# A change to a kernel

A Trainium2 kernel in raw Bass. Each change is traced through the code before it is run; then its result is given, and at the end why.

## The inputs

From the reference program:

~~~python
D_MODEL = 1024
BATCH = 1
SEQ = 1024
DEPTH = 2
PLE_DIM = 256
N_HEADS_DIFF = 4
DIFF_HEAD_DIM = 128
DIFF_HALF = DIFF_HEAD_DIM // 2
N_HEADS_FOX = 4
FOX_HEAD_DIM = 128
DIFF_W = N_HEADS_DIFF * DIFF_HEAD_DIM
FOX_W = N_HEADS_FOX * FOX_HEAD_DIM
MIX_W_EVEN = DIFF_W + FOX_W
EVEN_IN = 3 * DIFF_W + 3 * FOX_W + N_HEADS_FOX
Q_BLOCK = 128
GLA_HEADS = 4
GLA_DK = (D_MODEL // 2) // GLA_HEADS
GLA_DV = D_MODEL // GLA_HEADS
GLA_LOWRANK = 16
GLA_GATE_NORM = 16.0
GLA_CHUNK = 64
MIX_W_ODD = GLA_HEADS * GLA_DV
ODD_IN = 2 * GLA_HEADS * GLA_DK + 2 * GLA_HEADS * GLA_DV + GLA_LOWRANK
D_FF = 4 * D_MODEL
EPS = 1e-6
N_EVEN = (DEPTH + 1) // 2
N_ODD = DEPTH // 2
kernel_name = "hybrid_diff_fox_gla_trunk"
_drawn_inputs = setup_inputs
def setup_inputs(seed: int = 0) -> dict:
    key = jax.random.key(seed)
    ks = jax.random.split(key, 32)
    def nrm(k, shape, scale):
        return jax.random.normal(k, shape, jnp.float32) * scale
    def gain(k, shape):
        return 1.0 + 0.02 * jax.random.normal(k, shape, jnp.float32)
    return {
        "x": nrm(ks[0], (BATCH, SEQ, D_MODEL), 1.0),
        "p": nrm(ks[1], (DEPTH, BATCH, SEQ, PLE_DIM), 1.0),
        "norm_mix": gain(ks[2], (DEPTH, D_MODEL)),
        "norm_mlp": gain(ks[3], (DEPTH, D_MODEL)),
        "norm_ple": gain(ks[4], (DEPTH, D_MODEL)),
        "norm_final": gain(ks[5], (D_MODEL,)),
        "even_w_in": nrm(ks[6], (N_EVEN, D_MODEL, EVEN_IN), D_MODEL ** -0.5),
        "even_b_f": jax.random.uniform(ks[7], (N_EVEN, N_HEADS_FOX), jnp.float32, 1.0, 4.0),
        "lam_q1": nrm(ks[8], (N_EVEN, DIFF_HALF), 0.1),
        "lam_k1": nrm(ks[9], (N_EVEN, DIFF_HALF), 0.1),
        "lam_q2": nrm(ks[10], (N_EVEN, DIFF_HALF), 0.1),
        "lam_k2": nrm(ks[11], (N_EVEN, DIFF_HALF), 0.1),
        "diff_subln": gain(ks[12], (N_EVEN, DIFF_HEAD_DIM)),
        "even_w_o": nrm(ks[13], (N_EVEN, MIX_W_EVEN, D_MODEL), MIX_W_EVEN ** -0.5),
        "odd_w_in": nrm(ks[14], (N_ODD, D_MODEL, ODD_IN), D_MODEL ** -0.5),
        "odd_w_gk": nrm(ks[15], (N_ODD, GLA_LOWRANK, GLA_HEADS * GLA_DK), GLA_LOWRANK ** -0.5),
        "odd_b_gk": nrm(ks[16], (N_ODD, GLA_HEADS * GLA_DK), 0.1),
        "gla_onorm": gain(ks[17], (N_ODD, GLA_DV)),
        "odd_w_o": nrm(ks[18], (N_ODD, MIX_W_ODD, D_MODEL), MIX_W_ODD ** -0.5),
        "w_up": nrm(ks[19], (DEPTH, D_MODEL, D_FF), D_MODEL ** -0.5),
        "w_down": nrm(ks[20], (DEPTH, D_FF, D_MODEL), D_FF ** -0.5),
        "w_ple_gate": nrm(ks[21], (DEPTH, D_MODEL, D_MODEL), D_MODEL ** -0.5),
        "w_ple_proj": nrm(ks[22], (DEPTH, PLE_DIM, D_MODEL), PLE_DIM ** -0.5),
    }
def setup_inputs(seed=0):
    import zlib
    import numpy as np
    out = dict(_drawn_inputs(seed))
    spreads = {}
    factors = {'norm_ple': 49.634,
     'norm_final': 7.282,
     'lam_k1': 8.0,
     'lam_q2': 8.0,
     'diff_subln': 5.114,
     'odd_b_gk': 3.101,
     'gla_onorm': 30.901,
     'norm_mlp': 2.786}
    for name, (base, spread) in spreads.items():
        noise = np.random.default_rng([zlib.crc32(name.encode()), seed]).standard_normal(out[name].shape)
        drawn = base * np.exp(spread * noise) if base else spread * noise
        out[name] = __import__('jax').numpy.asarray(drawn.astype(out[name].dtype))
    for name, factor in factors.items():
        out[name] = (out[name] * factor).astype(out[name].dtype)
    return out
~~~

## The kernel

This version passes the check below. Parts that the changes do not touch are left out, as marked.

~~~python
from contextlib import ExitStack
import concourse.bass as bass
from concourse import mybir
from concourse.alu_op_type import AluOpType as ALU
F32 = mybir.dt.float32
F32R = mybir.dt.float32r
I32 = mybir.dt.int32
ACT = mybir.ActivationFunctionType
AX = mybir.AxisListType.X
ds = bass.ds
P = 128
D = 1024
SEQ = 1024
KT = D // P
HALF = SEQ // 2
NQT = SEQ // P
# ... lines 17 to 20 left out
DIFF_HEADS = 4
GLA_HEADS = 4
DK = 128
DV = 256
LOWRANK = 16
LEVELS = 7
# ... lines 27 to 29 left out
LAM_INIT = 0.8 - 0.6 * 1.0
# ... lines 31 to 58 left out
class Idx:
    def __init__(self, c, terms=()):
        self.c, self.terms = c, tuple(terms)
    def __add__(self, n):
        if isinstance(n, Idx):
            return Idx(self.c + n.c, self.terms + n.terms)
        return Idx(self.c + n, self.terms)
    def times(self, m):
        return Idx(self.c * m, [(k * m, r) for k, r in self.terms])
    def half(self):
        return Idx(self.c // 2, [(k // 2, r) for k, r in self.terms])
    @property
    def parity(self):
        assert all(k % 2 == 0 for k, _ in self.terms)
        return self.c % 2
    def at(self, add=0):
        v = self.c + add
        for k, r in self.terms:
            v = r * k + v
        return v
    def cols(self, n, scale=None, add=0):
        s = self.times(n if scale is None else scale)
        return ds(s.at(add), n)
class Chain:
    def __init__(self, eng, sem):
        self.eng, self.sem, self.base, self.n = eng, sem, Idx(0), 0
    def link(self, ins):
        self.n += 1
        ins.then_inc(self.sem, 1)
        self.eng.wait_ge(self.sem, self.base.at(self.n))
    def enter(self, reg, steps, start=0):
# ... lines 90 to 111 left out
def build_trunk(nc, x_t, p_t, panels, gains, b_f, lam_vec, g_sub, w_gk, b_gk, g_on, out_t):
    m_dram = nc.dram_tensor("level_masks", [P, 8 * P], F32, kind="Internal").ap()
    h_dram = nc.dram_tensor("h_spill", [KT, P, SEQ], F32, kind="Internal").ap()
    ctx = ExitStack()
    with ctx:
# ... lines 117 to 125 left out
        def sb(name, shape, dt=F32):
            return ctx.enter_context(nc.sbuf_tensor(name, shape, dt))
        def sem(name):
            return ctx.enter_context(nc.semaphore(name))
# ... lines 130 to 133 left out
        a_hi, a_lo, p_raw, pp = m["a_hi"], m["a_lo"], m["p_raw"], m["pp"]
# ... lines 135 to 147 left out
        v_t, c_row, q_raw, k_raw, lmask_built = m["v_t"], m["c_row"], m["q_raw"], m["k_raw"], m["lmask_built"]
        o_raw1, dec, lev, att = m["o_raw1"], m["dec"], m["lev"], m["att"]
# ... lines 150 to 158 left out
        h, prob = m["h"], m["prob"]
        q_hi, q_lo, k_hi, k_lo, v_hi, v_lo = (m[n] for n in ("q_hi", "q_lo", "k_hi", "k_lo", "v_hi", "v_lo"))
        q_t, k_t, vg_t, v_tok, b_cum, lmask = (m[n] for n in ("q_t", "k_t", "vg_t", "v_tok", "b_cum", "lmask"))
        wraw = sb("wraw", [P, 2, KT, P])
        whi = sb("whi", [P, 2, KT, P], F32R)
        wlo = sb("wlo", [P, 2, KT, P], F32R)
        rstd = sb("rstd", [P, SEQ])
        sumsq = sb("sumsq", [P, 2, HALF])
        m = overlay([("zt", [P, 2, HALF], F32), ("zs", [P, 2, HALF], F32)],
                    [("cm_hi", [P, SEQ], F32R), ("cm_lo", [P, SEQ], F32R)])
        zt, zs, cm_hi, cm_lo = m["zt"], m["zs"], m["cm_hi"], m["cm_lo"]
        ones = sb("ones", [P, P])
        ident = sb("ident", [P, P])
        ident_r = sb("ident_r", [P, P], F32R)
        mask_f = zt[:, 0, 0:P]
        mask_r = sb("mask_r", [P, P], F32R)
        negones_r = sb("negones_r", [DIFF_HEADS, P], F32R)
        gcol = sb("gcol", [P, 7 * KT])
        colc = sb("colc", [P, 64])
# ... lines 178 to 184 stand in the diff
        LAM1, LAM2 = 18, 19
        NEG, L, RL = 20, 24, 28
        C2 = 32
        EB = 40
        EPSC = 60
        MARK = 50
        gemm_ps = ctx.enter_context(nc.psum_tensor("gemm_ps", [P, 2, HALF], F32))
        s_ps = ctx.enter_context(nc.psum_tensor("s_ps", [P, 2, SEQ], F32))
        to_ps = ctx.enter_context(nc.psum_tensor("to_ps", [P, SEQ], F32))
        w_loaded = [sem("w_loaded0"), sem("w_loaded1")]
        w_hi_ready, w_lo_ready = sem("w_hi_ready"), sem("w_lo_ready")
        unit_ready, unit_free = sem("unit_ready"), sem("unit_free")
        x_hi_ready, x_lo_ready = sem("x_hi_ready"), sem("x_lo_ready")
# ... lines 198 to 204 stand in the diff
        vt_ready, v_hi_ready, v_lo_ready = sem("vt_ready"), sem("v_hi_ready"), sem("v_lo_ready")
        scores_ready, negmax_ready, exp_ready, w_ready = (sem("scores_ready"), sem("negmax_ready"),
                                                          sem("exp_ready"), sem("weights_ready"))
        coef_ready, scaled_ready = sem("coef_ready"), sem("scaled_ready")
        masks_stored, masks_loaded = sem("masks_stored"), sem("masks_loaded")
        tr_ready, tr_hi, tr_lo = sem("tr_ready"), sem("tr_hi"), sem("tr_lo")
        pv_ready, o_evacuated = sem("pv_ready"), sem("o_evacuated")
        sub_sq, sub_sum, sub_ms, sub_root, sub_done = (sem("sub_sq"), sem("sub_sum"), sem("sub_ms"),
                                                       sem("sub_root"), sem("sub_done"))
        fl_ready, fl_log = sem("fl_ready"), sem("fl_log")
        cm_hi_ready, cm_lo_ready = sem("cm_hi_ready"), sem("cm_lo_ready")
        h_loaded = [sem("h_loaded0"), sem("h_loaded1")]
        h_spilled, p_loaded, out_stored = sem("h_spilled"), sem("p_loaded"), sem("out_stored")
        p_hi_ready, p_lo_ready = sem("p_hi_ready"), sem("p_lo_ready")
        sig_ready, h_ready, final_ready, o_gated = sem("sig_ready"), sem("h_ready"), sem("final_ready"), sem("o_gated")
        gk_w, gk_sum, gk_in, gk_log = sem("gk_w"), sem("gk_sum"), sem("gk_in"), sem("gk_log")
        vtok_sum, vtok_ready = sem("vtok_sum"), sem("vtok_ready")
        dec_in, dec_exp, lev_ready, lev_sum, lev_done = (sem("dec_in"), sem("dec_exp"), sem("lev_ready"),
# ... lines 223 to 234 stand in the diff
            return slice(half * HALF, (half + 1) * HALF)
        @block.sync
        def _(sp):
            def load_panel(p):
                if not (isinstance(p.at(), int) and p.at() < 2):
                    sp.wait_ge(w_lo_ready, p.at(-1))
                sp.dma_start(wraw[:, p.parity].rearrange("p k m -> p (k m)"),
                             panels[p.cols(1)].rearrange("a p n -> p (a n)")).then_inc(w_loaded[p.parity], 16)
            def load_panels(first, count):
# ... lines 244 to 246 left out
                with sp.Fori(0, count // 2) as i:
                    for s in range(2):
                        load_panel(Idx(first + s, [(2, i)]))
            for layer, st in enumerate(PLAN):
# ... lines 251 to 256 left out
                def wo_and_residual(o, first):
                    for s in range(2):
                        load_panel(o + (st["wo"] + s))
                    if first:
                        sp.wait_ge(x_lo_ready, st["x_o"] + 16)
                        if layer == 1:
                            sp.wait_ge(h_spilled, 16 * KT)
                    src = x_t if layer == 0 else h_dram
                    for s in range(2):
                        if not (first and layer == 0):
                            sp.wait_ge(h_loaded[s], (o.half() + 4 * layer).times(16).at())
                        sp.dma_start(h[:, (o + s).cols(1)].rearrange("p a n -> p (a n)"),
                                     src[(o + s).cols(1)].rearrange("a p n -> p (a n)")).then_inc(h_loaded[s], 16)
# ... lines 270 to 278 left out
        def _(pe):
            def product(out, hi_w, lo_w, hi_x, lo_x, start, stop):
                nc.tensor.matmul(out, hi_w, hi_x, start=start, stop=False, skip_group_check=True)
                nc.tensor.matmul(out, hi_w, lo_x, start=False, stop=False, skip_group_check=True)
                return nc.tensor.matmul(out, lo_w, hi_x, start=False, stop=stop, skip_group_check=True)
            def norm_sums(n):
                pe.wait_ge(sq_added, 16 * (n + 1))
                for half in range(2):
                    nc.tensor.matmul(s_ps[:, 0, half_cols(half)], ones[:], sumsq[:, half], start=True,
                                     stop=True).then_inc(norm_sum, 1)
            def unit(p, half, hi, lo, x_base=None, k_order=range(KT), part=None):
# ... lines 290 to 295 left out
                for n, k in enumerate(k_order):
# ... lines 297 to 300 left out
                    last = product(gemm_ps[:, half], whi[:, s, k], wlo[:, s, k],
# ... lines 302 to 304 left out
            def panel(p, hi, lo, x_base=None, norm=None, k_order=range(KT)):
                for half in range(2):
                    unit(p, half, hi, lo, x_base, k_order)
                    if norm is not None and half == 0:
                        norm_sums(norm)
# ... lines 310 to 326 left out
            def attention(hd, diff, share):
# ... lines 328 to 344 left out
                def transposes(i, done, between):
                    pe.wait_ge(w_ready, hd.times(NQT).at(i + 1))
                    for g in range(GROUPS[i]):
# ... lines 348 to 353 left out
                        for j in range(4 * g, min(4 * g + 4, i + 1)):
                            last = nc.tensor.transpose(to_ps[:, (j - 4 * g) * P:(j - 4 * g + 1) * P],
                                                       prob[:, 1 if diff else i % 2, j * P:(j + 1) * P], ident[:])
                        last.then_inc(tr_ready, 1)
                def values(c):
                    pe.wait_ge(tr_lo, hd.times(GROUPS_HEAD).at(sum(GROUPS[:2 * c + 2])))
                    pe.wait_ge(o_evacuated, hd.times(4).at(c + 1))
                    for j in range(2 * c + 2):
                        q0 = P if j == 2 * c + 1 else 0
                        last = product(to_ps[:, HALF + q0:HALF + 256], v_hi[:, j], v_lo[:, j],
# ... lines 364 to 373 left out
                for t in range(NQT):
                    last = nc.tensor.transpose(to_ps[:, t * P:(t + 1) * P], v_t[:, t * P:(t + 1) * P], ident[:])
                last.then_inc(vt_ready, 1)
                fill(1)
                for i in range(NQT):
# ... lines 379 to 390 left out
                    if not diff and i == 1:
                        pe.wait_ge(sub_sq, hd.at(1 - SUB_LAG))
                        for half in range(2):
                            last = nc.tensor.matmul(s_ps[:, half, HALF:SEQ], ones[:], v_t[:, half_cols(half)],
                                                    start=True, stop=True)
                        last.then_inc(sub_sum, 1)
# ... lines 397 to 399 left out
            def gk_sums(hd):
                pe.wait_ge(gk_w, hd.at(1))
                for half in range(2):
                    last = nc.tensor.matmul(to_ps[:, half_cols(half)], wgk_h[:], gl_t[0:LOWRANK, half_cols(half)],
                                            start=True, stop=True)
                last.then_inc(gk_sum, 1)
            def gla_head(hd, share, first, v_panel, following):
                fill = filler(share, first)
                pe.wait_ge(unit_free, v_panel.times(2).at(2))
                if share.units != 8:
                    pe.wait_ge(on_ms, hd.at())
                for t in range(2):
                    for c in range(NQT):
                        last = nc.tensor.transpose(s_ps[:, t, c * P:(c + 1) * P], vg_t[:, t, c * P:(c + 1) * P], ident[:])
                last.then_inc(vtok_sum, 1)
                fill(0)
                pe.wait_ge(vtok_ready, hd.at(1))
                for lv in range(LEVELS + 1):
                    n = hd.times(LEVELS + 1)
                    if lv < LEVELS:
                        pe.wait_ge(lev_ready, hd.times(LEVELS).at(lv + 1))
                    if lv >= 2:
# ... lines 422 to 429 stand in the diff
                pe.wait_ge(ktok_in, hd.at(1))
                for c in range(NQT):
                    cs = slice(c * P, (c + 1) * P)
                    last = nc.tensor.transpose(to_ps[:, cs], k_dec[:, cs], ident[:])
                last.then_inc(ktok_sum, 1)
                fill(10)
                pe.wait_ge(ktok_ready, hd.at(1))
                pe.wait_ge(lev_done, hd.times(LEVELS + 1).at(LEVELS + 1))
                for c in range(NQT):
                    cs = slice(c * P, (c + 1) * P)
                    if c >= 1:
                        pe.wait_ge(st_ready, hd.times(NQT - 1).at(c))
                    if c < NQT - 1:
                        nc.tensor.matmul(to_ps[:, 0:DV], k_tok[:, cs], v_tok[:, c], start=True,
# ... lines 444 to 446 left out
                    for t in range(2):
                        out = s_ps[:, c % 2, t * P:(t + 1) * P]
                        last = nc.tensor.matmul(out, v_tok[:, c, t * P:(t + 1) * P], att[:, cs], start=True,
                                                stop=(c == 0))
                        if c >= 1:
                            last = nc.tensor.matmul(out, state_c(c - 1)[:, t * P:(t + 1) * P], q_dec[:, cs],
                                                    start=False, stop=True)
                    last.then_inc(gla_o, 1)
                    fill(11 + c)
# ... lines 456 to 466 stand in the diff
                st = PLAN[layer]
                stage(Idx(st["wo"]), KT, a_hi, a_lo, Idx(st["x_o"]), k_order=O_ORDER if layer == 0 else range(KT))
                def ff_chunk(c, first):
                    p = c.times(2 * KT) + st["mlp"]
                    if first:
                        stage(p, KT, b_hi, b_lo, Idx(st["x_mlp"]), st["norm"] + 1)
                    else:
                        stage(p, KT, b_hi, b_lo)
                    stage(p + KT, KT, a_hi, a_lo, c.times(16) + st["x_hid"])
                ff_chunk(Idx(0), True)
                with pe.Fori(1, CHUNKS) as c:
                    ff_chunk(Idx(0, [(1, c)]), False)
                panel(Idx(st["gate"]), b_hi, b_lo, Idx(st["x_ple"]), st["norm"] + 2)
                for j in range(4):
                    p = st["ple"] + j
                    s = p % 2
                    pe.wait_ge(w_lo_ready, p + 1)
                    if j == 0:
                        pe.wait_ge(p_lo_ready, layer + 1)
                        pe.wait_ge(norm_ms, 2 * (st["norm"] + 3))
                    half = j // 2
                    wh = whi[:, s].rearrange("p k m -> p (k m)")
                    wl = wlo[:, s].rearrange("p k m -> p (k m)")
                    for e in range(2):
                        pe.wait_ge(unit_free, 2 * p + e - 1)
                        for b in range(2):
                            for k in range(2):
                                o = k * HALF + (2 * e + b) * P
                                last = product(s_ps[:, e, half_cols(b)], wh[:, o:o + P], wl[:, o:o + P],
                                               a_hi[:, 4 + k, half_cols(half)], a_hi[:, 6 + k, half_cols(half)],
                                               k == 0, k == 1)
                        last.then_inc(unit_ready, 1)
                panel(Idx(st["gate"] + 5), b_hi, b_lo)
# ... lines 500 to 509 stand in the diff
                    attention(Idx(e, [(2, i)]), True, ATT_SHARE)
            for hd in range(DIFF_HEADS, HEADS):
                attention(Idx(hd), False, ATT_SHARE if hd < HEADS - 1 else NO_SHARE)
            rest_of_layer(0)
            st = PLAN[1]
            panel(Idx(st["mix"]), a_hi, a_lo, Idx(st["x_mix"]), st["norm"])
            gk_sums(Idx(0))
            p = Idx(st["heads"])
            for j in range(4):
                panel(p + j, a_hi, a_lo)
            gla_head(Idx(0), GLA_SHARE[8], p + 4, p + 1, True)
            with pe.Fori(1, GLA_HEADS - 1) as i:
                hd = Idx(0, [(1, i)])
                gla_head(hd, GLA_SHARE[12], hd.times(6) + (st["heads"] + 2), hd.times(6) + (st["heads"] - 1), True)
            gla_head(Idx(3), GLA_SHARE[4], Idx(st["heads"] + 20), Idx(st["heads"] + 17), False)
            for j in range(2):
                panel(Idx(st["heads"] + 22 + j), a_hi, a_lo)
            rest_of_layer(1)
            norm_sums(6)
# ... lines 529 to 535 stand in the diff
            gp.dma_start(colc[:, GON:GON + 2], g_on).then_inc(const_loaded, 16)
            gp.dma_start(wgk_all[:], w_gk).then_inc(const_loaded, 16)
            gp.dma_start(lam_in, lam_vec.rearrange("a n -> (a n)").partition_broadcast(P)).then_inc(const_loaded, 16)
            steps.link(nc.gpsimd.memset(ident[:], 0.0))
            steps.link(nc.gpsimd.affine_select(out=ident[:], in_=ident[:], compare_op=ALU.not_equal, fill=1.0,
                                               base=0, pattern=[[-1, P]], channel_multiplier=1))
            steps.link(nc.gpsimd.memset(mask_f, 0.0))
            nc.gpsimd.affine_select(out=mask_f, in_=mask_f, compare_op=ALU.is_ge, fill=MASKED,
                                    base=0, pattern=[[-1, P]], channel_multiplier=1).then_inc(gp_const, 1)
            def add_squares(n, o, half):
                a = o.times(2) + (16 * n + half)
                gp.wait_ge(sq_ready, a.at(1))
                return a
            def tile_squares(n, o, first):
                for half in range(2):
                    a = add_squares(n, o, half)
                    if first:
                        if n >= 1:
                            gp.wait_ge(norm_sum, 2 * n)
                        nc.gpsimd.tensor_copy(sumsq[:, half], zs[:, half]).then_inc(sq_added, 1)
                    else:
                        gp.wait_ge(sq_added, a.at(-1))
                        nc.gpsimd.tensor_tensor(sumsq[:, half], sumsq[:, half], zs[:, half],
                                                ALU.add).then_inc(sq_added, 1)
# ... lines 560 to 568 left out
            for lv in range(LEVELS):
                half_block = 64 >> lv
                v = lmask_built[:, lv].rearrange("p (b n) -> p b n", n=2 * half_block)
                nb = P // (2 * half_block)
                steps.link(nc.gpsimd.memset(v, 1.0))
                steps.link(nc.gpsimd.memset(v[:, :, 0:half_block], 0.0))
                steps.link(nc.gpsimd.affine_select(out=v, in_=v, compare_op=ALU.is_ge, fill=0.0, base=0,
                                                   pattern=[[-2 * half_block, nb], [0, 2 * half_block]],
                                                   channel_multiplier=1))
                steps.link(nc.gpsimd.affine_select(out=v, in_=v, compare_op=ALU.is_ge, fill=0.0,
                                                   base=half_block - 1,
                                                   pattern=[[2 * half_block, nb], [0, 2 * half_block]],
                                                   channel_multiplier=-1))
            steps.link(nc.gpsimd.tensor_copy(lmask_built[:, LEVELS], ident[:]))
            gp.dma_start(m_dram, lmask_built[:].rearrange("p a n -> p (a n)")).then_inc(masks_stored, 16)
            for layer, st in enumerate(PLAN):
                if layer == 1:
                    gp.wait_ge(h_spilled, 16 * KT)
# ... lines 587 to 592 stand in the diff
                gp.dma_start(p_raw[:], p_t[layer].rearrange("k p n -> p k n")).then_inc(p_loaded, 16)
                def spill(o):
                    gp.wait_ge(h_ready, o.times(2).at(2))
                    gp.dma_start(h_dram[o.cols(1)].rearrange("a p n -> p (a n)"),
                                 h[:, o.cols(1)].rearrange("p a n -> p (a n)")).then_inc(h_spilled, 16)
                all_squares(st["norm"] + 3, spill if layer == 0 else None)
        @block.scalar
        def _(act):
            steps = Chain(act, a_step)
            A = nc.scalar.activation
            eps = colc[:, EPSC:EPSC + 1]
            def w_hi(p):
                if p.at() is not None and isinstance(p.at(), int) and p.at() >= PANELS:
                    return
                act.wait_ge(w_loaded[p.parity], p.half().times(16).at(16))
                if not (isinstance(p.at(), int) and p.at() < 2):
                    act.wait_ge(unit_ready, p.times(2).at(-2))
                A(whi[:, p.parity], wraw[:, p.parity], ACT.Copy).then_inc(w_hi_ready, 1)
            def finish(n, o, half, next_hi):
                a = o.times(2) + (16 * n + half)
                src = h[:, o.cols(1), half_cols(half)].rearrange("p a n -> p (a n)")
                if not (isinstance(a.at(), int) and a.at() < 2):
                    act.wait_ge(sq_added, a.at(-1))
                A(zs[:, half], src, ACT.Square).then_inc(sq_ready, 1)
                if next_hi is not None:
                    A(next_hi[:, o.cols(1), half_cols(half)].rearrange("p a n -> p (a n)"), src, ACT.Copy,
                      scale=gcol[:, o.cols(1, add=KT * n)]).then_inc(x_hi_ready, 1)
            def norm_root_of(n):
                for half in range(2):
                    act.wait_ge(norm_sum, 2 * n + half + 1)
                    r = rstd[:, half_cols(half)]
                    A(r, s_ps[:, 0, half_cols(half)], ACT.Ln, scale=1.0 / D, bias=eps).then_inc(norm_ms, 1)
# ... lines 625 to 635 left out
            def split_qk(hd):
                act.wait_ge(unit_free, hd.times(6).at(6))
                A(q_hi[:], q_raw[:], ACT.Copy).then_inc(qk_hi_ready, 1)
                A(k_hi[:], k_raw[:], ACT.Copy).then_inc(qk_hi_ready, 1)
# ... lines 640 to 709 left out
            def log_sigmoid_part(x, t):
                steps.link(A(t, x, ACT.Abs))
                steps.link(A(t, t, ACT.Exp, scale=-1.0))
                return A(t, t, ACT.Ln, bias=colc[0:x.shape[0], ONE:ONE + 1])
# ... lines 714 to 720 left out
            def gla_head(hd, share, first, following):
# ... lines 722 to 728 left out
                for t in range(2):
                    last = A(v_tok[:, :, t * P:(t + 1) * P], s_ps[:, t].rearrange("p (c n) -> p c n", n=P), ACT.Copy)
# ... lines 731 to 746 left out
                for t, dst in enumerate((dec, lev)):
                    last = A(dst[:], o_raw1[:, (hd.times(2) + t).cols(1)].rearrange("p a n -> p (a n)"), ACT.Square)
# ... lines 749 to 761 left out
            def rest_of_layer(layer):
# ... lines 763 to 795 left out
                def sigmoid(p, o, half):
                    act.wait_ge(unit_free, p.times(2).at(half + 1))
                    act.wait_ge(sq_added, (o.times(2) + (16 * (st["norm"] + 3) + half)).at(-1))
                    A(zs[:, half], zt[:, half], ACT.Sigmoid).then_inc(sig_ready, 1)
# ... lines 800 to 802 left out
                def gate(o):
# ... lines 804 to 807 left out
                    w_hi(p + 2)
                act.wait_ge(p_loaded, 16 * (layer + 1))
                A(a_hi[:, 4:6], p_raw[:], ACT.Copy).then_inc(p_hi_ready, 1)
                for half in range(2):
                    sigmoid(Idx(st["gate"]), Idx(0), half)
                for j in range(5):
                    w_hi(Idx(st["gate"] + 2 + j))
                for half in range(2):
                    finish_gated(Idx(0), half)
                gate(Idx(1))
                with act.Fori(1, KT // 2 - 1) as i:
                    for s in range(2):
                        gate(Idx(s, [(2, i)]))
                for o in (KT - 2, KT - 1):
                    gate(Idx(o))
# ... lines 823 to 847 stand in the diff
            split_gates(Idx(DIFF_HEADS))
            for hd in range(DIFF_HEADS, HEADS):
                attention(Idx(hd), False, ATT_SHARE if hd < HEADS - 1 else NO_SHARE, hd < HEADS - 1)
            rest_of_layer(0)
            st = PLAN[1]
            w_hi(Idx(st["mix"] + 2))
            gk_logs(Idx(0))
            for j in range(4):
                w_hi(Idx(st["heads"] + 2 + j))
            gla_head(Idx(0), GLA_SHARE[8], Idx(st["heads"] + 4), True)
            with act.Fori(1, GLA_HEADS - 1) as i:
# ... lines 859 to 861 left out
                steps.leave(GLA_HEADS - 2, 2)
# ... lines 863 to 868 left out
        def _(dve):
            steps = Chain(dve, v_step)
            V = nc.vector
            def w_lo(p):
                if isinstance(p.at(), int) and p.at() >= PANELS:
                    return
                dve.wait_ge(w_hi_ready, p.at(1))
                V.tensor_tensor(wlo[:, p.parity], wraw[:, p.parity], whi[:, p.parity],
                                ALU.subtract).then_inc(w_lo_ready, 1)
            def tile_of(t, o, half):
                return t[:, o.cols(1), half_cols(half)].rearrange("p a n -> p (a n)")
            def split_lo(n, o, half, x, hi, lo):
                dve.wait_ge(x_hi_ready, x.at(1))
                V.scalar_tensor_tensor(tile_of(lo, o, half), tile_of(h, o, half), gcol[:, o.cols(1, add=KT * n)],
                                       tile_of(hi, o, half), ALU.mult, ALU.subtract).then_inc(x_lo_ready, 1)
            def norm_scale(n):
# ... lines 885 to 900 stand in the diff
                for n, (raw, hi, lo) in enumerate(((q_raw, q_hi, q_lo), (k_raw, k_hi, k_lo))):
                    dve.wait_ge(qk_hi_ready, hd.times(2).at(n + 1))
                    V.tensor_tensor(lo[:], raw[:], hi[:], ALU.subtract).then_inc(qk_lo_ready, 1)
            def split_gates(hd):
                dve.wait_ge(cm_hi_ready, hd.at(1 - DIFF_HEADS))
                V.scalar_tensor_tensor(cm_lo[0:DIFF_HEADS], c_row[0:DIFF_HEADS],
                                       ident[0:DIFF_HEADS, hd.cols(1, add=-DIFF_HEADS)],
                                       cm_hi[0:DIFF_HEADS], ALU.mult, ALU.subtract).then_inc(cm_lo_ready, 1)
            def split_o(src, pos, o):
                for half in range(2):
                    dve.wait_ge(x_hi_ready, pos.times(2).at(half + 1))
                    V.tensor_tensor(tile_of(a_lo, o, half), tile_of(src, o, half), tile_of(a_hi, o, half),
                                    ALU.subtract).then_inc(x_lo_ready, 1)
# ... lines 914 to 1000 left out
            def evacuate_vqk(p, u):
                half = u % 2
                dst = (vg_t[:, 0], vg_t[:, 1], q_t[:], k_t[:])[u // 2][:, half_cols(half)]
# ... lines 1004 to 1023 left out
            def gla_head(hd, share, first, following):
# ... lines 1025 to 1032 left out
                if following:
                    V.tensor_copy(wgk_h[:], wgk_all[:, (hd + 1).cols(DK)]).then_inc(gk_w, 1)
                def decays(lv):
                    hb = 64 >> lv
                    b = b_cum[:].rearrange("p (b n) -> p b n", n=2 * hb)
                    d = dec[:].rearrange("p (b n) -> p b n", n=2 * hb)
                    ref = b[:, :, hb - 1:hb].to_broadcast([P, SEQ // (2 * hb), hb])
                    V.tensor_tensor(d[:, :, 0:hb], ref, b[:, :, 0:hb], ALU.subtract)
                    V.tensor_tensor(d[:, :, hb:2 * hb], b[:, :, hb:2 * hb], ref, ALU.subtract).then_inc(dec_in, 1)
                def level(lv):
                    hb = 64 >> lv
                    dve.wait_ge(dec_exp, hd.times(LEVELS + 2).at(lv + 1))
                    if lv >= 1:
                        dve.wait_ge(lev_sum, hd.times(LEVELS + 1).at(lv))
                    d, t, kk, qq = (a[:].rearrange("p (b n) -> p b n", n=2 * hb) for a in (dec, lev, k_t, q_t))
                    V.tensor_tensor(t[:, :, 0:hb], d[:, :, 0:hb], kk[:, :, 0:hb], ALU.mult)
                    V.tensor_tensor(t[:, :, hb:2 * hb], d[:, :, hb:2 * hb], qq[:, :, hb:2 * hb],
                                    ALU.mult).then_inc(lev_ready, 1)
                    dve.wait_ge(lev_ready, hd.times(LEVELS).at(lv + 1))
                def place(lv):
                    dve.wait_ge(lev_sum, hd.times(LEVELS + 1).at(lv + 1))
# ... lines 1054 to 1062 stand in the diff
                    if lv + 1 < LEVELS:
                        decays(lv + 1)
                    else:
                        V.memset(colc[:, MARK + 1:MARK + 2], 0.0).then_inc(dec_in, 1)
                    if lv >= 1:
                        place(lv - 1)
                    take(1 + lv)
                place(LEVELS - 1)
                dve.wait_ge(dec_exp, hd.times(LEVELS + 2).at(LEVELS + 1))
                steps.link(V.tensor_tensor(q_dec[:], q_t[:], dec[:], ALU.mult))
                b = b_cum[:].rearrange("p (c n) -> p c n", n=P)
                V.tensor_tensor(dec[:].rearrange("p (c n) -> p c n", n=P),
                                b[:, :, P - 1:P].to_broadcast([P, NQT, P]), b, ALU.subtract).then_inc(dec_in, 1)
                dve.wait_ge(dec_exp, hd.times(LEVELS + 2).at(LEVELS + 2))
                V.tensor_tensor(k_dec[:], k_t[:], dec[:], ALU.mult).then_inc(ktok_in, 1)
                place(LEVELS)
                for c in range(NQT):
                    take(11 + c)
                    if c < NQT - 1:
                        dve.wait_ge(st_sum, hd.times(NQT - 1).at(c + 1))
                        if c == 0:
                            V.tensor_copy(state_c(0), to_ps[:, 0:DV]).then_inc(st_ready, 1)
                        else:
                            V.scalar_tensor_tensor(state_c(c), state_c(c - 1), colc[:, EB + c:EB + c + 1],
                                                   to_ps[:, 0:DV], ALU.mult, ALU.add).then_inc(st_ready, 1)
                        dve.wait_ge(st_ready, hd.times(NQT - 1).at(c + 1))
                    dve.wait_ge(gla_o, hd.times(NQT).at(c + 1))
                    V.tensor_copy(o_raw1[:, hd.times(2).cols(2, scale=1), c * P:(c + 1) * P],
                                  s_ps[:, c % 2, 0:DV].rearrange("p (t n) -> p t n", n=P)).then_inc(gla_o_free, 1)
# ... lines 1092 to 1098 left out
                for t in range(2):
                    o = o_raw1[:, (hd.times(2) + t).cols(1)].rearrange("p a n -> p (a n)")
                    last = V.tensor_tensor(o, o, dec[:], ALU.mult)
# ... lines 1102 to 1109 left out
            def rest_of_layer(layer):
# ... lines 1111 to 1175 left out
                V.tensor_tensor(a_hi[:, 6:8], p_raw[:], a_hi[:, 4:6], ALU.subtract).then_inc(p_lo_ready, 1)
# ... lines 1177 to 1179 left out
                for j in range(4):
                    for e in range(2):
                        o = 4 * (j % 2) + 2 * e
                        dve.wait_ge(unit_ready, 2 * (st["ple"] + j) + e + 1)
                        V.tensor_copy(pp[:, o:o + 2, half_cols(j // 2)],
                                      s_ps[:, e].rearrange("p (a n) -> p a n", n=HALF)).then_inc(unit_free, 1)
# ... lines 1186 to 1191 left out
                with dve.Fori(1, KT // 2 - 1) as i:
                    steps.enter(i, 4, 1)
                    for s in range(2):
                        gate(Idx(s, [(2, i)]))
                    steps.leave(KT // 2 - 2, 4)
                for o in (KT - 2, KT - 1):
                    gate(Idx(o))
                next_lo(Idx(KT - 1), 1)
            V.memset(ones[:], 1.0).then_inc(const_ready, 1)
            V.memset(colc[:, QS:QS + DIFF_HEADS], 64 ** -0.5).then_inc(o_evacuated, 1)
# ... lines 1202 to 1224 stand in the diff
                dve.wait_ge(unit_ready, half + 1)
# ... lines 1226 to 1240 stand in the diff
                for e in range(2):
                    attention(Idx(e, [(2, i)]), True, ATT_SHARE, True)
                steps.leave(DIFF_HEADS // 2, links)
            split_gates(Idx(DIFF_HEADS))
            dve.wait_ge(masks_stored, 16)
            for hd in range(DIFF_HEADS, HEADS):
                attention(Idx(hd), False, ATT_SHARE if hd < HEADS - 1 else NO_SHARE, hd < HEADS - 1)
            rest_of_layer(0)
            st = PLAN[1]
            norm_scale(st["norm"])
            for half in range(2):
                dve.wait_ge(unit_ready, 2 * st["mix"] + half + 1)
                V.tensor_tensor(gl_t[0:LOWRANK, half_cols(half)], bank(half, LOWRANK), rstd[0:LOWRANK, half_cols(half)],
                                ALU.mult).then_inc(unit_free, 1)
# ... lines 1255 to 1281 left out
def kernel(**inputs):
# ... lines 1283 to 1286 left out
    def panel(w):
        k, n = w.shape
        return w.reshape(k // P, P, n // P, P).transpose(2, 1, 0, 3).reshape(n // P, P, -1)
# ... lines 1290 to 1301 left out
    cols = lambda w, c: panel(w[:, c:c + P])
    stream = [panel(padded(even[:, 6 * W:]))]
    for hd in range(HEADS):
# ... lines 1305 to 1316 left out
    gains = [g for i in range(2) for g in (a["norm_mix"][i], a["norm_mlp"][i], a["norm_ple"][i])]
# ... lines 1318 to 1339 left out
~~~

## The check

Each version is built for the chip and then run in the instruction-level simulator with its race detector on. The run must end, and the outputs must be finite and agree with the reference within bounds. A version can fail by a data race, a semaphore race, a deadlock, NaN or inf, wrong values, a read of memory that it has not written, or a refusal by the build. The simulator fills memory that was never written with NaN and refuses most reads of bytes that still belong to an earlier tile.

## Change 1, to the kernel above

~~~diff
--- before.py
+++ after.py
@@ -178,7 +178,7 @@
         state = sb("state", [P, 2, DV])
         wgk_all = sb("wgk_all", [LOWRANK, GLA_HEADS * DK])
         wgk_h = sb("wgk_h", [LOWRANK, DK])
-        lam_in = zs[:, 1, 0:256]
+        lam_in = k_raw[:, 0:256]
         QS = 0
         ONE, NEGLAM = 8, 9
         GSUB, BF, BGK, GON = 10, 11, 12, 16
@@ -198,7 +198,7 @@
         sq_ready, sq_added = sem("sq_ready"), sem("sq_added")
         norm_sum, norm_ms, norm_root = sem("norm_sum"), sem("norm_ms"), sem("norm_root")
         x_loaded = [sem(f"x_loaded{o}") for o in range(KT)]
-        const_loaded, const_ready = sem("const_loaded"), sem("const_ready")
+        gains_loaded, const_loaded, const_ready = sem("gains_loaded"), sem("const_loaded"), sem("const_ready")
         gp_const, lam_exp, ph_ready = sem("gp_const"), sem("lam_exp"), sem("ph_ready")
         v_step, a_step, g_step = sem("v_step"), sem("a_step"), sem("g_step")
         qk_hi_ready, qk_lo_ready = sem("qk_hi_ready"), sem("qk_lo_ready")
@@ -223,12 +223,16 @@
                                                          sem("lev_sum"), sem("lev_done"))
         ktok_in, ktok_sum, ktok_ready = sem("ktok_in"), sem("ktok_sum"), sem("ktok_ready")
         gla_o, gla_o_free, st_sum, st_ready = sem("gla_o"), sem("gla_o_free"), sem("st_sum"), sem("st_ready")
-        on_sq, on_sum, on_ms, on_root = sem("on_sq"), sem("on_sum"), sem("on_ms"), sem("on_root")
+        on_sq, on_added, on_sum = sem("on_sq"), sem("on_added"), sem("on_sum")
+        on_ms, on_root = sem("on_ms"), sem("on_root")
         block = ctx.enter_context(nc.Block())
         def task(hd, i, mp, diff):
             if diff:
                 return hd.times(2 * NQT) + (2 * i + mp)
             return hd.times(NQT) + (DIFF_HEADS * NQT + i)
+        def second_halves(a, lv):
+            hb = 64 >> lv
+            return a.rearrange("p (b n) -> p b n", n=2 * hb)[:, :, hb:2 * hb]
         def state_c(c):
             return state[:, c % 2]
         def half_cols(half):
@@ -422,8 +426,11 @@
                         pe.wait_ge(lev_done, n.at(lv - 1))
                     for c in range(NQT):
                         cs = slice(c * P, (c + 1) * P)
-                        kk, qq = (lev, lev) if lv < LEVELS else (k_t, q_t)
-                        last = nc.tensor.matmul(s_ps[:, lv % 2, cs], kk[:, cs], qq[:, cs], start=True, stop=True)
+                        if lv < LEVELS:
+                            last = nc.tensor.matmul(second_halves(s_ps[:, lv % 2, cs], lv), lev[:, cs],
+                                                    second_halves(lev[:, cs], lv), start=True, stop=True)
+                        else:
+                            last = nc.tensor.matmul(s_ps[:, lv % 2, cs], k_t[:, cs], q_t[:, cs], start=True, stop=True)
                     last.then_inc(lev_sum, 1)
                     fill(1 + lv)
                 fill(9)
@@ -456,11 +463,10 @@
                 if following:
                     gk_sums(hd + 1)
                 fill(19)
-                pe.wait_ge(on_sq, hd.at(1))
-                for half in range(2):
-                    for t, sq in enumerate((dec, lev)):
-                        last = nc.tensor.matmul(s_ps[:, 0, half_cols(half)], ones[:], sq[:, half_cols(half)],
-                                                start=(t == 0), stop=(t == 1))
+                pe.wait_ge(on_added, hd.at(1))
+                for half in range(2):
+                    last = nc.tensor.matmul(s_ps[:, 0, half_cols(half)], ones[:], dec[:, half_cols(half)],
+                                            start=True, stop=True)
                 last.then_inc(on_sum, 1)
                 fill(20)
             def rest_of_layer(layer):
@@ -500,10 +506,20 @@
                 stage(Idx(st["gate"] + 6), KT - 2, b_hi, b_lo)
             st = PLAN[0]
             pe.wait_ge(const_ready, 1)
-            pe.wait_ge(gp_const, 1)
-            panel(Idx(st["mix"]), a_hi, a_lo, Idx(st["x_mix"]), st["norm"])
+            for k in range(KT):
+                for p in range(2):
+                    if k == 0:
+                        pe.wait_ge(w_lo_ready, p + 1)
+                    for half in range(2):
+                        pe.wait_ge(x_lo_ready, 2 * k + half + 1)
+                        out = gemm_ps[:, half] if p == 0 else to_ps[:, half_cols(half)]
+                        last = product(out, whi[:, p, k], wlo[:, p, k], a_hi[:, k, half_cols(half)],
+                                       a_lo[:, k, half_cols(half)], k == 0, k == KT - 1)
+                        if k == KT - 1:
+                            last.then_inc(unit_ready, 1)
+            norm_sums(st["norm"])
             pe.wait_ge(ph_ready, 1)
-            for j in range(3):
+            for j in range(1, 3):
                 panel(Idx(st["heads"] + j), a_hi, a_lo)
             with pe.Fori(0, DIFF_HEADS // 2) as i:
                 for e in range(2):
@@ -529,7 +545,7 @@
         @block.gpsimd
         def _(gp):
             steps = Chain(gp, g_step)
-            gp.dma_start(gcol[:], gains).then_inc(const_loaded, 16)
+            gp.dma_start(gcol[:], gains).then_inc(gains_loaded, 16)
             gp.dma_start(colc[:, GSUB:GSUB + 1], g_sub).then_inc(const_loaded, 16)
             gp.dma_start(colc[0:DIFF_HEADS, BF:BF + 1], b_f).then_inc(const_loaded, 16)
             gp.dma_start(colc[:, BGK:BGK + GLA_HEADS], b_gk).then_inc(const_loaded, 16)
@@ -587,6 +603,9 @@
                     gp.wait_ge(x_lo_ready, st["x_mix"] + 16)
                     gp.wait_ge(masks_stored, 16)
                     gp.dma_start(lmask[:].rearrange("p a n -> p (a n)"), m_dram).then_inc(masks_loaded, 16)
+                    with gp.Fori(0, GLA_HEADS) as hd:
+                        gp.wait_ge(on_sq, hd + 1)
+                        nc.gpsimd.tensor_tensor(dec[:], dec[:], lev[:], ALU.add).then_inc(on_added, 1)
                 all_squares(st["norm"] + 1)
                 all_squares(st["norm"] + 2)
                 gp.wait_ge(unit_ready, 2 * st["gate"])
@@ -823,25 +842,29 @@
                 norm_root_of(st["norm"] + 3)
             for o in range(KT):
                 act.dma_start(h[:, o], x_t[o]).then_inc(x_loaded[o], 16)
-            act.wait_ge(const_loaded, 16 * 7)
             act.wait_ge(gp_const, 1)
             A(ident_r[:], ident[:], ACT.Copy)
             A(mask_r[:], mask_f, ACT.Copy)
-            act.wait_ge(const_ready, 2)
+            act.wait_ge(const_ready, 1)
             A(negones_r[:], ones[0:DIFF_HEADS], ACT.Copy, scale=-1.0).then_inc(ph_ready, 1)
-            A(colc[:, LAM1:LAM1 + 2], colc[:, LAM1:LAM1 + 2], ACT.Exp).then_inc(lam_exp, 1)
-            w_hi(Idx(0))
+            act.wait_ge(gains_loaded, 16)
             for o in range(KT):
                 act.wait_ge(x_loaded[o], 16)
                 for half in range(2):
                     finish(0, Idx(o), half, a_hi)
-            w_hi(Idx(1))
+                if o == 0:
+                    w_hi(Idx(0))
+                    w_hi(Idx(1))
             norm_root_of(0)
-            for p in range(2, 6):
+            act.wait_ge(const_ready, 2)
+            A(colc[:, LAM1:LAM1 + 2], colc[:, LAM1:LAM1 + 2], ACT.Exp).then_inc(lam_exp, 1)
+            w_hi(Idx(2))
+            act.wait_ge(fl_ready, 1)
+            log_sigmoid_part(prob[0:DIFF_HEADS, 0], prob[0:DIFF_HEADS, 1]).then_inc(fl_log, 1)
+            for p in range(3, 5):
                 w_hi(Idx(p))
             split_qk(Idx(0))
-            act.wait_ge(fl_ready, 1)
-            log_sigmoid_part(prob[0:DIFF_HEADS, 0], prob[0:DIFF_HEADS, 1]).then_inc(fl_log, 1)
+            w_hi(Idx(5))
             with act.Fori(0, DIFF_HEADS // 2) as i:
                 for e in range(2):
                     attention(Idx(e, [(2, i)]), True, ATT_SHARE, True)
@@ -885,16 +908,17 @@
                 dve.wait_ge(norm_root, 2 * n + 2)
             def bank(half, rows=P):
                 return gemm_ps[0:rows, half]
-            def evacuate_raw(hd, u):
+            def evacuate_raw(hd, u, src=None):
                 p = hd.times(3) + (PLAN[0]["heads"] + u // 2)
                 half = u % 2
+                src = bank(half) if src is None else src
                 dve.wait_ge(unit_ready, p.times(2).at(half + 1))
                 dst = (q_raw, k_raw, v_t)[u // 2][:, half_cols(half)]
                 if u < 2:
-                    V.scalar_tensor_tensor(dst, bank(half), colc[:, hd.cols(1, add=QS)],
+                    V.scalar_tensor_tensor(dst, src, colc[:, hd.cols(1, add=QS)],
                                            rstd[:, half_cols(half)], ALU.mult, ALU.mult).then_inc(unit_free, 1)
                 else:
-                    V.tensor_tensor(dst, bank(half), rstd[:, half_cols(half)], ALU.mult).then_inc(unit_free, 1)
+                    V.tensor_tensor(dst, src, rstd[:, half_cols(half)], ALU.mult).then_inc(unit_free, 1)
                 if half:
                     w_lo(p + 2)
             def split_qk(hd):
@@ -1054,9 +1078,14 @@
                     if lv >= 1:
                         dve.wait_ge(lev_done, hd.times(LEVELS + 1).at(lv))
                     V.memset(colc[:, MARK + 2 + lv:MARK + 3 + lv], 0.0)
+                    hb, lo = (64 >> lv, 64 >> lv) if lv < LEVELS else (P, 0)
+                    shape = [P, NQT, P // (lo + hb), lo + hb]
+                    split = dict(c=NQT, n=lo + hb)
                     mask = lmask[:, lv:lv + 1].bitcast(I32).to_broadcast([P, NQT, P])
-                    V.copy_predicated(att[:].rearrange("p (c n) -> p c n", n=P), mask,
-                                      s_ps[:, lv % 2].rearrange("p (c n) -> p c n", n=P)).then_inc(lev_done, 1)
+                    mask = mask.rearrange("p c (b n) -> p c b n", n=lo + hb)[:, :, :, lo:]
+                    V.copy_predicated(att[:].rearrange("p (c b n) -> p c b n", **split)[:, :, :, lo:], mask,
+                                      s_ps[:, lv % 2].rearrange("p (c b n) -> p c b n", **split)[:, :, :, lo:]
+                                      ).then_inc(lev_done, 1)
                 decays(0)
                 for lv in range(LEVELS):
                     level(lv)
@@ -1202,23 +1231,19 @@
             V.memset(colc[:, QS + DIFF_HEADS:QS + HEADS], 128 ** -0.5)
             V.memset(colc[:, EPSC:EPSC + 1], EPS)
             steps.link(V.memset(colc[:, ONE:ONE + 1], 1.0))
-            dve.wait_ge(const_loaded, 16 * 7)
+            dve.wait_ge(gains_loaded, 16)
+            for o in range(KT):
+                for half in range(2):
+                    split_lo(0, Idx(o), half, Idx(2 * o + half), a_hi, a_lo)
+                if o == 0:
+                    w_lo(Idx(0))
+                    w_lo(Idx(1))
+            dve.wait_ge(const_loaded, 16 * 6)
             for t in range(2):
-                steps.link(V.tensor_tensor(zt[:, 1, t * 64:(t + 1) * 64], lam_in[:, 2 * t * 64:(2 * t + 1) * 64],
+                steps.link(V.tensor_tensor(k_raw[:, 256 + t * 64:256 + (t + 1) * 64], lam_in[:, 2 * t * 64:(2 * t + 1) * 64],
                                            lam_in[:, (2 * t + 1) * 64:(2 * t + 2) * 64], ALU.mult))
-            V.tensor_reduce(colc[:, LAM1:LAM1 + 2], zt[:, 1, 0:128].rearrange("p (t n) -> p t n", t=2), AX,
+            V.tensor_reduce(colc[:, LAM1:LAM1 + 2], k_raw[:, 256:384].rearrange("p (t n) -> p t n", t=2), AX,
                             ALU.add).then_inc(const_ready, 1)
-            w_lo(Idx(0))
-            for o in range(KT):
-                for half in range(2):
-                    split_lo(0, Idx(o), half, Idx(2 * o + half), a_hi, a_lo)
-            dve.wait_ge(lam_exp, 1)
-            steps.link(V.tensor_tensor(colc[:, NEGLAM:NEGLAM + 1], colc[:, LAM2:LAM2 + 1], colc[:, LAM1:LAM1 + 1],
-                                       ALU.subtract))
-            steps.link(V.tensor_scalar(colc[:, NEGLAM:NEGLAM + 1], colc[:, NEGLAM:NEGLAM + 1], LAM_INIT, None,
-                                       ALU.subtract))
-            steps.link(V.tensor_scalar(colc[:, GSUB:GSUB + 1], colc[:, GSUB:GSUB + 1], 1.0 - LAM_INIT, None, ALU.mult))
-            w_lo(Idx(1))
             norm_scale(0)
             F = DIFF_HEADS
             for half in range(2):
@@ -1226,15 +1251,25 @@
                 V.tensor_tensor(prob[0:F, 0, half_cols(half)], bank(half, F), rstd[0:F, half_cols(half)],
                                 ALU.mult).then_inc(unit_free, 1)
             w_lo(Idx(2))
-            for u in range(6):
-                evacuate_raw(Idx(0), u)
-            split_qk(Idx(0))
+            for u in range(2):
+                evacuate_raw(Idx(0), u, to_ps[:, half_cols(u)])
+            dve.wait_ge(unit_free, 2)
             V.tensor_scalar(prob[0:F, 0], prob[0:F, 0], colc[0:F, BF:BF + 1], None, ALU.add).then_inc(fl_ready, 1)
-            V.memset(c_row[:], 0.0)
+            dve.wait_ge(lam_exp, 1)
+            steps.link(V.tensor_tensor(colc[:, NEGLAM:NEGLAM + 1], colc[:, LAM2:LAM2 + 1], colc[:, LAM1:LAM1 + 1],
+                                       ALU.subtract))
+            steps.link(V.tensor_scalar(colc[:, NEGLAM:NEGLAM + 1], colc[:, NEGLAM:NEGLAM + 1], LAM_INIT, None,
+                                       ALU.subtract))
+            steps.link(V.tensor_scalar(colc[:, GSUB:GSUB + 1], colc[:, GSUB:GSUB + 1], 1.0 - LAM_INIT, None, ALU.mult))
             dve.wait_ge(fl_log, 1)
             log_sigmoid(prob[0:F, 0], prob[0:F, 1], 1.0)
             steps.link(V.memset(prob[0:F, 0], 1.0))
-            steps.link(V.tensor_tensor_scan(c_row[0:F], prob[0:F, 0], prob[0:F, 1], 0.0, ALU.mult, ALU.add))
+            V.tensor_tensor_scan(c_row[0:F], prob[0:F, 0], prob[0:F, 1], 0.0, ALU.mult, ALU.add)
+            for u in range(2, 4):
+                evacuate_raw(Idx(0), u)
+            split_qk(Idx(0))
+            for u in range(4, 6):
+                evacuate_raw(Idx(0), u)
             with dve.Fori(0, DIFF_HEADS // 2) as i:
                 links = 2 * NQT
                 steps.enter(i, links)
~~~

### Trace

**Step 1. Hunks in order.**
- `lam_in` moves from `zs[:, 1, 0:256]` to `k_raw[:, 0:256]`.
- New semaphore `gains_loaded`; `gcol` no longer counts in `const_loaded`.
- New `on_added` and helper `second_halves(a, lv)`.
- PE GLA levels: the output in `s_ps[:, lv % 2]` and the moving operand shrink to second halves.
- PE output norm: one matmul per half on `dec`, gated by `on_added`.
- PE prologue: panels 0 and 1 interleaved over k, into `gemm_ps` and `to_ps`; then `norm_sums`, `ph_ready` and heads 1..2.
- Pool: `gains` on its own semaphore; a `Fori` adding `lev` into `dec`.
- ACT prologue reordered: `w_hi`, lambda exponential, `log_sigmoid_part`, `split_qk`.
- `evacuate_raw` gains `src`.
- `copy_predicated` runs on second halves for `lv < LEVELS`.
- DVE prologue reordered: `split_lo`, `w_lo`, lambda, evacuation, scan; the `c_row` memset goes.

**Step 2. Constants and `lam_in`.** Pool's printed DMAs on `const_loaded` are now `g_sub`, `b_f`, `b_gk`, `g_on`, `w_gk` and `lam_vec`: six, and DVE waits `16 * 6`, the full count, so every one has landed. `gcol` alone gives `gains_loaded` 16; both ACT and DVE wait for it before `finish` and `split_lo`. The product of `lam_in` goes to `k_raw[:, 256:384]`, disjoint from columns 0:256. Evacuation into `k_raw` starts at `u=2`, later on DVE. The overlay that holds `k_raw` is left out, so aliasing there is not judged.

**Step 3. Does ACT read `EPSC` too early?** `norm_root_of(0)` now precedes `act.wait_ge(const_ready, 2)`. It waits `norm_sum`, which PE raises after `x_lo_ready` reached 16. DVE raises `x_lo_ready` after `steps.link(V.memset(colc[:, ONE:ONE + 1], 1.0))`, which follows the EPSC memset and waits for its own completion. The order is transitive and holds.

**Step 4. PE prologue, first trip k=0.** p=0 waits `w_lo_ready` 1, then `x_lo_ready` 1 and 2; p=1 waits `w_lo_ready` 2. ACT issues `finish(0, 0, 0)`, `finish(0, 0, 1)`, `w_hi(0)`, `w_hi(1)`. DVE issues two `split_lo`, then `w_lo(0)` (waits `w_hi_ready` 1) and `w_lo(1)` (waits 2). All are met. Middle trip k=4: waits `x_lo_ready` 9 and 10, supplied by `split_lo` o=4. Last trip k=7: 15 and 16, and `unit_ready` climbs to 1, 2, 3, 4 in the order p0h0, p0h1, p1h0, p1h1.

Each of the four outputs is 512 fp32, one 2 KiB bank. The Trainium skill's PSUM page says a starting matmul clears only its own bank's bits, so four open groups in four banks do not disturb each other.

**Step 5. ACT against DVE after the norm.** ACT's queue, in order: `norm_root_of(0)`; wait `const_ready` 2; Exp with `lam_exp`; `w_hi(Idx(2))`; `act.wait_ge(fl_ready, 1)`; `log_sigmoid_part` with `fl_log`; `w_hi(3)`, `w_hi(4)`; `split_qk`; `w_hi(5)`.

DVE's queue, in order: lambda, `const_ready` to 2; `norm_scale(0)`; units 0 and 1 into `prob`; `w_lo(Idx(2))`; `evacuate_raw(Idx(0), u, ...)` for u = 0, 1; wait `unit_free` 2; `V.tensor_scalar(...).then_inc(fl_ready, 1)`; wait `lam_exp`.

The panel numbers: `p = hd.times(3) + (PLAN[0]["heads"] + u // 2)`. `PLAN` is left out, but the stream starts with one mix panel, `stream = [panel(padded(even[:, 6 * W:]))]`, followed by the heads, so `heads` is 1. The removed order agrees: `w_lo` 0, 1, 2 and then 3, 4, 5 from `evacuate_raw`, matching `w_hi` 0 to 5. PE agrees too: its p=1 product is what DVE takes from `to_ps`.

- u=0: p=1, half=0; DVE waits `unit_ready` 3, which is met, and increments `unit_free` to 3. No `w_lo`.
- u=1: p=1, half=1; DVE waits `unit_ready` 4, met; `unit_free` becomes 4. Then `if half: w_lo(p + 2)` runs `w_lo(3)`.

`w_lo(3)` starts with `dve.wait_ge(w_hi_ready, p.at(1))`, that is, `w_hi_ready >= 4`. Is 4 reachable at that point? Only `w_hi` increments `w_hi_ready` in the printed code. By ACT's order, before its `fl_ready` wait it has issued `w_hi(0)`, `w_hi(1)` and `w_hi(2)`: the value is 3. The fourth increment is `w_hi(3)`, first item of `for p in range(3, 5)`, behind `act.wait_ge(fl_ready, 1)`.

The only printed increment of `fl_ready` is the DVE `tensor_scalar`, behind `w_lo(3)` in DVE's queue. DVE therefore holds at `w_hi_ready >= 4` with 3, and ACT holds at `fl_ready >= 1` with 0.

**Step 6. Can anything break the cycle?** `w_lo` returns early only for `p >= PANELS`; 3 is far below the panel count. ACT and DVE queues are strict FIFO by the skill's PSUM page, and a `wait_ge` on the queue precedes what follows, so ACT does not reach `w_hi(3)` first. Before the change, ACT ran `for p in range(2, 6)` ahead of the `fl_ready` wait, so 4 was reached independently. The cycle is closed by the reorder itself and does not depend on timing.

PE meanwhile: after `ph_ready`, panel 2 runs once `w_lo_ready` is 3, since `w_lo(2)` waits `w_hi_ready` 3, met. Panel 3 needs `w_lo_ready` 4, never given, so PE stops also. The SP loads past that point stop on `w_lo_ready`. Nothing outside can raise `w_hi_ready`.

**Step 7. Remaining places, briefly.**
- `c_row` without memset: the printed DVE reader uses `c_row[0:DIFF_HEADS]`, which the scan writes; the ACT reader is left out.
- Level matmul: for lv=0 the output covers columns 64:128 of each 128; the predicated copy has `lo=64`, `hb=64`, shape n=128, and reads only 64:128. For lv=6, `hb=1`, odd columns on both sides. For lv=7, `hb=P, lo=0`, whole blocks. Writer and reader agree.
- Pool add: both operands are SBUF, legal for that engine; it waits `on_sq` hd+1 and raises `on_added` hd+1, as PE expects. The ACT `on_sq` increment is left out.
- `to_ps` reuse: the first attention transposes need `v_t`, evacuated after `to_ps` was read on the same engine.

**Step 8. Weighing.** No earlier data race or bad read was found in the printed prologue, and later code is not reached. The cycle between `w_lo(3)` on DVE and the `fl_ready` wait on ACT occurs on every schedule, before the first attention head. The forecast is a run that does not end.

Verdict before the run: it deadlocks (chance of passing: 4 in 100).

### Result

The version deadlocked.

~~~text
DeadlockException: Deadlock detected!
simulate(): machine quiescent with 14 timeline(s) still parked — deadlock:
  Core 0: DVE waits for ACT, ACT waits for DVE.
  The program has branches, so an instruction said to be still to come may never run.
  Core 0: DVE is stuck at I-10160 (TensorTensor, kernel.py:899): w_hi_ready (Sem102) is 3 and must be >= 4. ACT I-7915 (Activation, kernel.py:629) would add 1, but comes 5 instructions after I-7908, where ACT is stuck; 74 more instructions would add to it.
  Core 0: ACT is stuck at I-79
~~~

## Trying a fix

Step 5 found this fault. DVE's stuck wait, `w_hi_ready` at 3 where 4 is needed, is `w_lo(3)`. ACT's missing increment is `w_hi(3)`, behind its `fl_ready` wait. ACT's own line is cut. The repair issues `w_hi(3)` before that wait.

~~~diff
--- before.py
+++ after.py
@@ -860,8 +860,8 @@
             A(colc[:, LAM1:LAM1 + 2], colc[:, LAM1:LAM1 + 2], ACT.Exp).then_inc(lam_exp, 1)
             w_hi(Idx(2))
+            w_hi(Idx(3))
             act.wait_ge(fl_ready, 1)
             log_sigmoid_part(prob[0:DIFF_HEADS, 0], prob[0:DIFF_HEADS, 1]).then_inc(fl_log, 1)
-            for p in range(3, 5):
-                w_hi(Idx(p))
+            w_hi(Idx(4))
             split_qk(Idx(0))
             w_hi(Idx(5))
~~~

`w_hi(3)` needs `unit_ready` 4, which the interleaved products supply, and its load needs `w_lo_ready` 2. DVE then passes `w_lo(3)` and raises `fl_ready`. `w_hi(4)` stays before `split_qk`, and `w_hi(5)` after it, matching DVE's order. No count or space changes. The remaining risk is code never reached: the missing `c_row` memset, the strided level products and the Pool addition. These look sound where printed, so a pass is likely. Chance of passing: 82 in 100.

The patched version passed the check.

The run confirms that the cycle is gone and that the previously unreached code, the missing `c_row` memset and the Pool addition included, passes the simulator's check; the patched version was not run on a chip, and no hunk was tested alone. The patch cures the fault. It gives up only the place of `w_hi(3)` after `log_sigmoid_part`; the rest of the reordered prologue stays. The printed lines show no second place to mend.

## Why change 1 failed

The rule comes from the code's waits and the Trainium skill's PSUM page, which calls the ScalarE and VectorE queues strict FIFO: an increment queued behind a wait cannot help to meet that wait. Before the change ACT ran `w_hi` for panels 2 to 5 ahead of its `fl_ready` wait, and DVE raised `fl_ready` only after all six evacuations.

A chip would hang too, as the skill's page on hangs lists unsatisfiable semaphore waits as a cause; not run.

The trace in hindsight. The forecast before the first run was right. Step 5 decided it, and its count holds. Step 5 took `heads` as 1 from the visible start of `stream`, and step 6 took PANELS as far above 3; both rest on left-out lines. The run agrees with the first, and DVE's stop inside `w_lo(3)` shows that PANELS is above 3, which is all that the step needs. Steps 2 and 7 left open what `k_raw` may overlay, the ACT reader of `c_row` and the `on_sq` increment. The patched version keeps these unchanged and passes the check, which settles them for the simulator only.

To carry over. When a change moves a wait ahead of a block of increments on one in-order queue, count the semaphore value reached before that wait and compare it with every wait, helpers' hidden ones such as `w_lo(p + 2)` included, that the other engine meets before it releases the moved wait.
